# A change to a kernel

A Trainium2 kernel in raw Bass. Each change is traced through the code before it is run; then its result is given, and at the end why.

## The inputs

From the reference program:

~~~python
D_MODEL = 2048
BATCH = 1
SEQ = 256
DEPTH = 1
DIFF_HEADS = 8
DIFF_D = 64
NSA_HEADS = 8
NSA_KV = 2
NSA_GROUP = NSA_HEADS // NSA_KV
NSA_DK = 128
NSA_DV = 128
CMP_LEN = 32
CMP_STRIDE = 16
CMP_HIDDEN = 256
SLC_LEN = 64
SLC_TOPK = 16
WINDOW = 512
N_BUCKETS = 32
MAX_DISTANCE = 128
D_FF = 5632
CONV_W = 3
Q_BLOCK = 128
EPS = 1e-6
NEG = -1e30
FORCE = 1e30
TINY = 1e-30
DIFF_QK = DIFF_HEADS * 2 * DIFF_D
DIFF_V = DIFF_HEADS * 2 * DIFF_D
NSA_Q = NSA_HEADS * NSA_DK
NSA_K = NSA_KV * NSA_DK
NSA_V = NSA_KV * NSA_DV
N_GATES = NSA_HEADS * 3
SPLIT_SIZES = (DIFF_QK, DIFF_QK, DIFF_V, NSA_Q, NSA_K, NSA_V, NSA_K, NSA_V, NSA_K, NSA_V, N_GATES)
IN_COLS = 2 * DIFF_QK + DIFF_V + NSA_Q + 3 * (NSA_K + NSA_V) + N_GATES
MIX_WIDTH = DIFF_HEADS * 2 * DIFF_D + NSA_HEADS * NSA_DV
ATTN_WIDTH = D_MODEL // 2
HEAD_DIM = 64
N_Q_HEADS = ATTN_WIDTH // HEAD_DIM
N_KV_HEADS = 2
GROUP = N_Q_HEADS // N_KV_HEADS
KV_WIDTH = N_KV_HEADS * HEAD_DIM
WINDOW_2 = 128
BLOCK = 128
def setup_inputs(seed=0):
    out = dict(first_inputs(seed))
    for name, value in second_inputs(seed + 1).items():
        if name != "x":
            out[name + "_2"] = value
    return out
def setup_inputs(seed=0):
    import zlib
    import numpy as np
    out = dict(_drawn_inputs(seed))
    spreads = {}
    factors = {'lambda_q2': 8.0,
     'cmp_pos_k': 8.0,
     'conv_b': 5.884,
     'rnn_lb_logits_2': 8.0,
     'rnn_norm_gain_2': 3.908}
    for name, (base, spread) in spreads.items():
        noise = np.random.default_rng([zlib.crc32(name.encode()), seed]).standard_normal(out[name].shape)
        drawn = base * np.exp(spread * noise) if base else spread * noise
        out[name] = __import__('jax').numpy.asarray(drawn.astype(out[name].dtype))
    for name, factor in factors.items():
        out[name] = (out[name] * factor).astype(out[name].dtype)
    return out
~~~

## The kernel

This version passes the check below. Parts that the changes do not touch are left out, as marked.

~~~python
import math
import numpy as np
import concourse.bass as bass
from concourse import mybir
from contextlib import ExitStack
F32 = mybir.dt.float32
F32R = mybir.dt.float32r
I32 = mybir.dt.int32
ALU = mybir.AluOpType
ACT = mybir.ActivationFunctionType
AX = mybir.AxisListType
P = 128
D = 2048
S = 256
# ... lines 15 to 42 left out
TILE = 1024
NW = 512
TC = TILE // NW
FW = 256
FC = TILE // FW
FT = 2 * KC // FC
# ... lines 49 to 158 left out
def build(nc, w, out, scratch, roots):
# ... lines 160 to 162 left out
    def ev(name):
        if name not in sems:
            sems[name] = ctx.enter_context(nc.semaphore(name))
        return sems[name]
    with ctx:
# ... lines 168 to 263 left out
        both = ExitStack()
# ... lines 265 to 271 left out
        PS = ctx.enter_context(nc.psum_tensor("PS", [P, 8, 512], F32))
# ... lines 273 to 279 left out
        def gain_of(turn, c):
            if turn == "mix1":
                at = GAIN["subln"] if c < HD else GAIN["one"]
            elif turn == "mix2":
# ... lines 284 to 303 left out
        def tok_order(eng, name, tile, take, before, defer, extra, ahead, beside=None):
# ... lines 305 to 383 left out
        def _(sp):
# ... lines 385 to 403 left out
            def feat(name):
                m, c0, other, step = UP[name]
                with sp.Fori(0, G[name].blocks) as i:
                    for j in range(FT):
                        q, kh = j // (FT // 2), j % (FT // 2)
                        src = m[kh * FC * P:(kh + 1) * FC * P, bass.ds(i * step + (c0 + q * other), FW)]
                        tile_in(j, i * FT + (G[name].first + j), src.rearrange("(c p) n -> p c n", p=P),
                                stage[:, j, :].rearrange("p (c n) -> p c n", c=FC))
# ... lines 412 to 417 left out
            for n in range(REGION1_TILES):
                if n < IN1_TILES:
                    k, j = in1_block(n)
                    kind, col, wd = IN1_BLOCKS[k]
                    chunks = TC if kind == "tok" else FC
# ... lines 423 to 433 left out
            for n in range(IN2_TILES):
                k, j = in2_block(n)
                kind, col, wd = IN2_BLOCKS[k]
                chunks = TC if kind == "tok" else FC
# ... lines 438 to 451 left out
        def _(pool):
# ... lines 453 to 487 left out
            def compress_in(j):
                m = (w["cmp_k_w1"], w["cmp_v_w1"])[j // 8][0]
                r = (j % 8) * FC * P
                if j >= 4:
                    pool.wait_ge(ev("cmp_used"), j - 3)
                pool.dma_start(cmpw[:, j % 4, :].rearrange("p (c n) -> p c n", c=FC),
                               m[r:r + FC * P, :].rearrange("(c p) n -> p c n", p=P)).then_inc(ev(f"cmp_in{j % 4}"), 16)
            pool.wait_ge(ev("actlo_n1"), KC)
# ... lines 496 to 553 left out
        def _(act):
# ... lines 555 to 560 left out
            def last_squares(name, sums_of, t):
# ... lines 562 to 564 left out
                elif t == 0:
# ... lines 566 to 1572 left out
        def _(pe):
# ... lines 1574 to 1618 left out
            def tok(name, lhs, up=None, turned=None, extra=None, between=None):
# ... lines 1620 to 1644 left out
                    pairs = 0
                elif name in NORMED and pairs:
                    pairs -= 1
                if pairs:
                    with pe.Fori(0, pairs) as i:
                        for b in range(2):
                            one(i, b, i * (2 * T) + (g.first + b * T))
                for b in range(2 * pairs, g.blocks):
                    if extra is not None:
                        extra(b)
                    one(None, b, g.first + b * T)
            def feat(name, down=None, turned=None):
                g = G[name]
                def one(i, s):
                    new = turned is not None and isinstance(i, int) and i == 0
                    pe.wait_ge(ev("pre_done"), i + (g.acc + 1))
                    if s == 1 and down is not None:
                        pe.wait_ge(ev("acc_free"), 2 + G[down].acc + G[down].blocks)
                    for j in range(FT):
                        if new and j == 1:
                            last_chunks(turned)
                        pe.wait_ge(ev("hi_done"), i * FT + (g.first + j + 1))
                        for c in range(FC):
                            k = j % (FT // 2) * FC + c
                            if new and j < FT // 2:
                                pe.wait_ge(ev("actlo_" + turned), k + 1)
                            for f in range(2):
                                o = PS[:, 4 * (s ^ g.turned) + 2 * (j // (FT // 2)) + f, :]
                                at = slice(c * FW + f * P, c * FW + (f + 1) * P)
                                nc.tensor.matmul(o, whi[:, j % SPLITS, at], actu[:, k, :], start=k == 0, stop=False)
                        pe.wait_ge(ev("lo_done"), i * FT + (g.first + j + 1 + STAGES))
                        for c in range(FC):
                            k = j % (FT // 2) * FC + c
                            for f in range(2):
                                o = PS[:, 4 * (s ^ g.turned) + 2 * (j // (FT // 2)) + f, :]
                                at = slice(c * FW + f * P, c * FW + (f + 1) * P)
                                last = nc.tensor.matmul(o[:, S:2 * S], wlo[:, j % SPLITS, at], actu[:, k, 0:S],
                                                        start=False, stop=k == KC - 1)
                        last.then_inc(ev("tile_used"), 1)
                if turned is not None:
                    one(0, 0)
                    one(1, 1)
                with pe.Fori(1 if turned is not None else 0, g.blocks // 2) as r:
                    for s in range(2):
                        one(r * 2 + s, s)
            def first_turn(t, chunks):
                for c in chunks:
                    at = (c % 2) * S + t * P
                    last = nc.tensor.transpose(PS[:, c // 2, at:at + P], x[:, t, c * P:(c + 1) * P], ident[:, :])
                    if t == 1 and c % 2:
                        last.then_inc(ev("turned_n1"), 1)
            pe.sem_inc(ev("tile_used"), SPLITS)
            pe.wait_ge(ev("ident_in"), 16)
            pe.wait_ge(ev("first_vec_in"), 16)
            nc.tensor.transpose(PS[:, 7, 0:16], vecs[0:16, 0, :], ident[0:16, 0:16]).then_inc(ev("first_vec_mm"), 1)
            pe.wait_ge(ev("x_in0"), 16)
            first_turn(0, range(0, 10))
            pe.wait_ge(ev("tab_in"), 32)
            nc.tensor.matmul(PS[0:16, 5, 0:SK], tab, hot, start=True, stop=True).then_inc(ev("urow_mm"), 1)
            pe.wait_ge(ev("x_in1"), 16)
            first_turn(1, range(0, 10))
            pe.wait_ge(ev("urow"), 2)
            first_turn(0, range(10, KC))
            first_turn(1, range(10, KC))
            def other_vectors():
                pe.wait_ge(ev("actlo_n1"), KC)
                pe.wait_ge(ev("vecs_in"), 16 * 6)
                pe.wait_ge(ev("more_vecs_in"), 16 * 7)
                nc.tensor.transpose(PS[:, 7, 0:90], vecs[0:90, 0, :], ident[0:90, 0:90])
                nc.tensor.transpose(PS[:, 7, 128:192], vecs[0:64, 1, :], ident[0:64, 0:64])
                for j in range(4):
                    last = nc.tensor.transpose(PS[:, 6, j * P:j * P + 88], vecs[0:88, 2 + j, :], ident[0:88, 0:88])
                last.then_inc(ev("more_vecs_mm"), 1)
            def root_row_made():
                pe.wait_ge(ev("diag"), TT)
                pe.wait_ge(ev("constants_set"), 2)
                for t in range(TT):
                    last = nc.tensor.matmul(PS[:, 4, t * P:(t + 1) * P], ones[:, :], rootd[:, t, :], start=True, stop=True)
                last.then_inc(ev("row_mm"), 1)
            def in1_tile(n):
# ... lines 1725 to 1733 stand in the diff
                        pe.wait_ge(ev("in1_tok"), 2 * IN1_TOK[k - 2] + 2)
                pe.wait_ge(ev("hi_done"), n + 1)
                if kind != "feat":
                    pe.wait_ge(ev("lo_done"), n + 1 + STAGES)
# ... lines 1738 to 1743 stand in the diff
                    pe.wait_ge(ev("lo_done"), n + 1 + STAGES)
                    for c in range(FC):
                        at_k = FC * j + c
                        for f in range(2):
                            o, at = PS[:, bank + f, :], slice(c * FW + f * P, c * FW + (f + 1) * P)
                            last = nc.tensor.matmul(o[:, S:2 * S], wlo[:, s, at], act1[:, at_k, 0:S], start=False, stop=at_k == KC - 1)
                else:
                    last = tok_tile(bank, s, wd, TC * j)
                last.then_inc(ev("tile_used"), 1)
            def tok_tile(bank, s, wd, first):
                for c in range(TC):
                    at_k = first + c
                    h, l = whi[:, s, c * wd:(c + 1) * wd], wlo[:, s, c * wd:(c + 1) * wd]
                    for t in range(TT):
                        o = PS[:, bank + t, 0:wd]
                        ah, al = act1[:, at_k, t * P:(t + 1) * P], act1[:, at_k, S + t * P:S + (t + 1) * P]
                        nc.tensor.matmul(o, ah, h, start=at_k == 0, stop=False)
                        nc.tensor.matmul(o, ah, l, start=False, stop=False)
                        last = nc.tensor.matmul(o, al, h, start=False, stop=at_k == KC - 1)
                return last
            def out1_here(n):
                b, q = out1_tile(n)
                if q == 0:
                    if b == 0:
                        pe.wait_ge(ev("in1_join"), len(IN1_FEAT))
                    if b == 1:
                        pe.wait_ge(ev("in1_tok"), 2 * len(IN1_TOK))
                    if b == 3:
                        pe.wait_ge(ev("actlo_mix1"), KC)
                    if b == 2:
                        pe.wait_ge(ev("diff_o"), HD)
                        pe.wait_ge(ev("actlo_mix1"), HN + 4)
                if b < 2:
                    pe.wait_ge(ev("actlo_mix1"), TC * (q + 1))
                pe.wait_ge(ev("lo_done"), n + 1 + STAGES)
                tok_tile(2 * (b % 2) + 4 * (b // 2), n % SPLITS, NW, TC * q).then_inc(ev("tile_used"), 1)
            def compress_tile(j):
                v = j // 8
                pe.wait_ge(ev("blocks_done"), 4 * (v + 1) + 1)
                if v:
                    pe.wait_ge(ev("part_out"), 1)
                pe.wait_ge(ev(f"cmp_in{j % 4}"), 16 * (j // 4 + 1))
                for l in range(FC):
                    last = nc.tensor.matmul(PS[32 * l:32 * l + 32, 7, 0:HID],
                                            blocks[:, v, FC * (j % 8) + l, :, :].rearrange("p g c -> p (g c)"),
                                            cmpw[:, j % 4, l * HID:(l + 1) * HID], start=j % 8 == 0, stop=j % 8 == 7)
                last.then_inc(ev("cmp_used"), 1)
            def hidden():
                pe.wait_ge(ev("part_out"), 2)
                pe.wait_ge(ev("keep_in"), 48)
                for n in range(4):
                    last = nc.tensor.matmul(PS[:, 7, n * 32:(n + 1) * 32], part[:, n // 2, n % 2 * P:(n % 2 + 1) * P], stack[:, :],
                                            start=True, stop=True)
                last.then_inc(ev("hidden_mm"), 1)
            def compressed_keys():
                pe.wait_ge(ev("w2_in"), 32)
                pe.wait_ge(ev("hid_done"), 1)
                for a in range(2):
                    nc.tensor.matmul(PS[:, 7, 0:32], w2[:, 0, a, :], hid[:, 0, a, :], start=a == 0, stop=a == 1)
                for i in range(4):
                    for g in range(NKV):
                        for a in range(2):
                            last = nc.tensor.matmul(PS[32 * i:32 * i + 16, 7, S + g * P:S + (g + 1) * P],
                                                    hid[:, 1, a, g * 16:g * 16 + 16], w2[:, 1, a, :], start=a == 0, stop=a == 1)
                last.then_inc(ev("kc_mm"), 1)
            def compressed_logits():
                pe.wait_ge(ev("kc_out"), 1)
                for g in range(NKV):
                    for i in range(4):
                        last = nc.tensor.matmul(PS[32 * i:32 * i + 32, 7, g * S:(g + 1) * S], kcT[:, :], NQ[:, 4 * g + i, :],
                                                start=True, stop=True)
                last.then_inc(ev("cmp_mm"), 1)
            def logits_turn():
                pe.wait_ge(ev("logits_out"), 1)
                for t in range(TT):
                    for g in range(NKV):
                        last = nc.tensor.transpose(PS[:, 7, t * S + g * P:t * S + (g + 1) * P], logitsT[:, g, t, :], ident[:, :])
                last.then_inc(ev("logits_mm"), 1)
            def compressed_turn(k):
                pe.wait_ge(ev("cmp_probs"), 1)
# ... lines 1824 to 1886 left out
            def diff_values(r):
# ... lines 1888 to 1891 left out
                elif r <= 4:
                    pe.wait_ge(ev("diff_o"), r)
                elif r == 6:
# ... lines 1895 to 1958 left out
            def in2_tile(n):
# ... lines 1960 to 1964 left out
                elif j == 0 and k > 14:
                    pe.wait_ge(ev("in2_tok"), 2 * TOK_NO[k - 2] + 2)
                elif k < 14 and j == 0 and k >= 2:
# ... lines 1968 to 1978 left out
                if kind == "feat":
                    for c in range(FC):
                        at_k = FC * j + c
                        for f in range(2):
                            o, at = PS[:, banks[f], :], slice(c * FW + f * P, c * FW + (f + 1) * P)
                            nc.tensor.matmul(o, whi[:, s, at], act2[:, at_k, :], start=at_k == 0, stop=False)
                    pe.wait_ge(ev("lo_done"), G["in2"].first + n + 1 + STAGES)
                    for c in range(FC):
                        at_k = FC * j + c
                        for f in range(2):
                            o, at = PS[:, banks[f], :], slice(c * FW + f * P, c * FW + (f + 1) * P)
                            last = nc.tensor.matmul(o[:, S:2 * S], wlo[:, s, at], act2[:, at_k, 0:S], start=False, stop=at_k == KC - 1)
                else:
                    for t in range(TT):
                        if t == 1 and j == 0 and k >= 14:
                            pe.wait_ge(ev("in2_tok"), 2 * TOK_NO[k - 1] + 1)
                        for c in range(TC):
                            at_k = TC * j + c
                            h, l = whi[:, s, c * wd:(c + 1) * wd], wlo[:, s, c * wd:(c + 1) * wd]
                            o = PS[:, banks[t], 0:wd]
                            ah, al = act2[:, at_k, t * P:(t + 1) * P], act2[:, at_k, S + t * P:S + (t + 1) * P]
                            nc.tensor.matmul(o, ah, h, start=at_k == 0, stop=False)
                            nc.tensor.matmul(o, ah, l, start=False, stop=False)
                            last = nc.tensor.matmul(o, al, h, start=False, stop=at_k == KC - 1)
# ... lines 2003 to 2044 left out
            def level(e):
# ... lines 2046 to 2061 left out
                elif e < 5:
                    square(4 + (e + 1) % 4, key, qd)
                elif e == 5:
# ... lines 2065 to 2071 left out
                elif e == 6:
# ... lines 2073 to 2165 left out
~~~

## The check

Each version is built for the chip and then run in the instruction-level simulator with its race detector on. The run must end, and the outputs must be finite and agree with the reference within bounds. A version can fail by a data race, a semaphore race, a deadlock, NaN or inf, wrong values, a read of memory that it has not written, or a refusal by the build. The simulator fills memory that was never written with NaN and refuses most reads of bytes that still belong to an earlier tile.

## Change 1, to the kernel above

~~~diff
--- before.py
+++ after.py
@@ -1725,9 +1725,7 @@
                 k, j = in1_block(n)
                 kind, _, wd = IN1_BLOCKS[k]
                 bank, s = 2 * (k % 2), n % SPLITS
-                if k == 0:
-                    pe.wait_ge(ev("actlo_n1"), FC * (j + 1))
-                elif j == 0 and k >= 2:
+                if j == 0 and k >= 2:
                     if k - 2 in IN1_FEAT:
                         pe.wait_ge(ev("in1_join"), IN1_FEAT[k - 2] + 1)
                     else:
@@ -1738,6 +1736,8 @@
                 if kind == "feat":
                     for c in range(FC):
                         at_k = FC * j + c
+                        if k == 0:
+                            pe.wait_ge(ev("actlo_n1"), max(FC, at_k + 1))
                         for f in range(2):
                             o, at = PS[:, bank + f, :], slice(c * FW + f * P, c * FW + (f + 1) * P)
                             nc.tensor.matmul(o, whi[:, s, at], act1[:, at_k, :], start=at_k == 0, stop=False)
~~~

### Trace

1. Hunks, in order.
   - Hunk 1, `in1_tile`: the tile-level `pe.wait_ge(ev("actlo_n1"), FC * (j + 1))` for k == 0 goes, and the `elif j == 0 and k >= 2` becomes an `if`. Semaphores touched: `actlo_n1`, and by position `in1_join` and `in1_tok`.
   - Hunk 2, the "feat" branch: inside the chunk loop, for k == 0, a wait on `actlo_n1` for `max(FC, at_k + 1)` before the two hi matmuls of that chunk. These write banks `bank + f` and read `whi` and `act1[:, at_k, :]`.

2. Does the `if` alter any other block? For k == 0 the test `k >= 2` is false, so nothing is waited there. For k == 1 both forms do nothing; for k >= 2 both enter the same `in1_join`/`in1_tok` choice. This closes on the condition itself.

3. Is block 0 a feature block, so that the new wait runs at all? `IN1_BLOCKS` is left out. `FW = 256` and `FC = TILE // FW` give FC = 4; `TC = 1024 // 512` = 2. `FT = 2 * KC // FC`, and D = 2048 over P = 128 points to KC = 16. A feature block has 4 tiles, so the removed waits were 4, 8, 12, 16. A token block of 8 tiles would have asked for up to 32, while `pool.wait_ge(ev("actlo_n1"), KC)` and `other_vectors` treat 16 as complete. `FC * (j + 1)` therefore fits only a feature block.

4. Thresholds by hand.
   - j = 0, at_k = 0..3: `max(4, 1..4)` = 4 each time.
   - j = 1, at_k = 4..7: 5, 6, 7, 8.
   - j = 2, at_k = 8..11: 9 to 12.
   - j = 3, at_k = 12..15: 13 to 16.
   
   No threshold exceeds 16. Each chunk c is read after count c + 1. The final threshold of each tile equals the removed one.

5. Can chunk 4 be read at count 5 before both its halves exist? The hi matmul reads `act1[:, at_k, :]`, both hi and lo columns. The increments of `actlo_n1` are left out. The printed `feat` uses `pe.wait_ge(ev("actlo_" + turned), k + 1)` before reading `actu[:, k, :]`, so the naming convention is a count per chunk in order. For `n1`, the total KC agrees with one count per chunk. An out-of-order or two-engine producer cannot be excluded from the printed lines, but nothing printed suggests one.

6. PSUM: why the floor of FC? `first_turn` puts chunk c in `PS[:, c // 2, ...]`, so chunks 0..3 lie in banks 0 and 1. Block 0 has `bank = 0` and writes banks 0 and 1 with `start=True` at at_k == 0. A threshold of 1 would let TensorE overwrite chunks 1..3 before they were taken out, and collide with their readers; the Trainium skill's PSUM page says that two engines on one bank and quadrant at once raise an error. The first wait is 4, exactly as before, so banks 0 and 1 are as free as before. Later chunks are drained from banks 2..7, which block 0 does not touch.

7. Does an early start in j = 1 race with the writer of chunks 5..7? TensorE at at_k = 4 reads only `act1[:, 4, :]`; the writer of chunk 5 fills a different middle index. Disjoint bytes, so this closes.

8. The lo loop: `act1[:, at_k, 0:S]` is read after the whole hi loop, in the same TensorE stream, by which time count 4(j + 1) has been waited for. `pe.wait_ge(ev("lo_done"), n + 1 + STAGES)` still stands between. Closed.

9. Could the new order, `hi_done` before `actlo_n1`, deadlock? PE needed both counts before the tile's matmuls anyway, and signals nothing between the two waits. `tile_used` comes after the last lo matmul in both versions. The first hi matmuls of j >= 1 need fewer counts than before, so progress is only earlier. The transposes feeding `actlo_n1`, the last of them `first_turn(0, range(10, KC))` and `first_turn(1, range(10, KC))`, are issued before the helper definitions.

10. Did later work rely on the removed wait? After tile j, PE has still observed 4(j + 1). `other_vectors` waits for KC itself before banks 6 and 7. `root_row_made` writes bank 4, formerly chunks 8 and 9; its call site is left out, but the count observed at any tile boundary is unchanged.

11. Weighing. No fault found. The riskiest new access is the read of `act1[:, 4, :]` at count 5, closed by `max(FC, at_k + 1)` together with the per-chunk counting; the floor closes the bank 0 and 1 hazard. The remaining doubt is the unprinted producer of `actlo_n1`. The forecast is that the version passes.

Verdict before the run: it passes the check (chance of passing: 91 in 100).

### Result

The version passed the check.

## Why change 1 passed

A near version failed with a data race:

~~~text
PsumBankConflict: PSUM bank conflict (core 0): PE WRITE(PS) and the earlier DVE READ(PS) both use PSUM bank 0, partitions 0-31, and nothing orders them: the earlier instruction is DVE instruction #5 and engine PE is only synchronized with DVE instructions through #4.
[cut]
~~~

From that version to this one:

~~~diff
--- before.py
+++ after.py
@@ -1738,5 +1738,5 @@
                         at_k = FC * j + c
                         if k == 0:
-                            pe.wait_ge(ev("actlo_n1"), at_k + 1)
+                            pe.wait_ge(ev("actlo_n1"), max(FC, at_k + 1))
                         for f in range(2):
                             o, at = PS[:, bank + f, :], slice(c * FW + f * P, c * FW + (f + 1) * P)
~~~

The riskiest place is the start of block 0. `first_turn` transposes chunk c into `PS[:, c // 2, ...]`, so chunks 0 to 3 lie in banks 0 and 1. Block 0 has `bank = 2 * (k % 2)` = 0, and its first hi matmuls write those same banks with `start=at_k == 0`. All four chunks must be taken out first, although the matmul reads only chunk 0 of `act1`.

`max(FC, at_k + 1)` keeps the count at 4 for chunks 0 to 3, which is what the removed `FC * (j + 1)` asked for at j = 0. From chunk 4 on the count is at_k + 1; those chunks leave banks 2 to 7, which block 0 does not write.

The near version waited for `at_k + 1`, that is 1, and the message reports a PE write of `PS` in bank 0 against DVE instruction #5, a read of bank 0, with PE synchronized only through #4. The pair is likely block 0's first matmul and the read of a chunk still in bank 0; the DVE lines are left out. The rule comes from the message and from the Trainium skill's PSUM page: two engines on one bank and quadrant must be ordered.

The trace in hindsight. The forecast was right. Step 6 decided it: it found that chunks 0 to 3 share banks 0 and 1 with block 0's output and that a threshold of 1 would collide with the readers. The near version's message bears this out for bank 0; a conflict in bank 1 was not run on its own. 

Steps 3 and 5 rested on left-out lines: the kind of block 0 in `IN1_BLOCKS`, the value of KC, and the increments of `actlo_n1`. The pass settles, for the simulator's race detector, that counting chunk by chunk covers the reads of `act1[:, at_k, :]`. It settles nothing about the chip.

To carry over. When a wait on a whole tile is split into waits per chunk, check that it did not also free the PSUM banks that the first matmul overwrites: find the chunk held in those banks that is counted last and keep the first threshold at least as high as its count.
